# A change to a kernel

A Trainium2 kernel in raw Bass for eight cores. Each change is traced through the code before it is run; then its result is given, and at the end why.

## The inputs

From the reference program:

~~~python
D_MODEL = 1024
BATCH = 1
SEQ = 1024
DEPTH = 1
D_MIX = D_MODEL
ATTN_HEADS = 8
HEAD_DIM = 64
D_ATTN = ATTN_HEADS * HEAD_DIM
D_CONV = D_MIX - D_ATTN
CONV_GROUPS = 8
CONV_K = 31
DILATED_PATTERNS = ((128, 1), (512, 4), (2048, 16))
BLK = 128
D_FF = 2816
D_IN = 3 * D_ATTN + 2 * D_CONV
EPS = 1e-6
kernel_name = "hybrid_dilated_attn_conformer_conv_macaron"
_drawn_inputs = setup_inputs
def setup_inputs(seed: int = 0) -> dict:
    key = jax.random.key(seed)
    ks = jax.random.split(key, 20)
    L = DEPTH
    def nrm(k, shape, scale):
        return jax.random.normal(k, shape, jnp.float32) * scale
    def gain(k, shape):
        return 1.0 + 0.02 * jax.random.normal(k, shape, jnp.float32)
    return {
        "x": jax.random.normal(ks[0], (BATCH, SEQ, D_MODEL), jnp.float32),
        "ffn1_norm": gain(ks[1], (L, D_MODEL)),
        "ffn1_w_gate": nrm(ks[2], (L, D_MODEL, D_FF), D_MODEL ** -0.5),
        "ffn1_w_up": nrm(ks[3], (L, D_MODEL, D_FF), D_MODEL ** -0.5),
        "ffn1_w_down": nrm(ks[4], (L, D_FF, D_MODEL), D_FF ** -0.5),
        "mix_norm": gain(ks[5], (L, D_MODEL)),
        "w_in": nrm(ks[6], (L, D_MODEL, D_IN), D_MODEL ** -0.5),
        "q_norm": gain(ks[7], (L, HEAD_DIM)),
        "k_norm": gain(ks[8], (L, HEAD_DIM)),
        "conv_w": nrm(ks[9], (L, CONV_K, D_CONV), CONV_K ** -0.5),
        "conv_b": nrm(ks[10], (L, D_CONV), 0.02),
        "conv_ln_g": gain(ks[11], (L, D_CONV)),
        "conv_ln_b": nrm(ks[12], (L, D_CONV), 0.02),
        "w_out": nrm(ks[13], (L, D_MIX, D_MODEL), D_MIX ** -0.5),
        "ffn2_norm": gain(ks[14], (L, D_MODEL)),
        "ffn2_w_gate": nrm(ks[15], (L, D_MODEL, D_FF), D_MODEL ** -0.5),
        "ffn2_w_up": nrm(ks[16], (L, D_MODEL, D_FF), D_MODEL ** -0.5),
        "ffn2_w_down": nrm(ks[17], (L, D_FF, D_MODEL), D_FF ** -0.5),
    }
def setup_inputs(seed=0):
    import zlib
    import numpy as np
    out = dict(_drawn_inputs(seed))
    spreads = {}
    factors = {'ffn1_norm': 6.081,
     'mix_norm': 5.854,
     'q_norm': 8.0,
     'k_norm': 8.0,
     'conv_b': 29.312,
     'conv_ln_g': 47.432,
     'conv_ln_b': 56.912,
     'ffn2_norm': 7.826}
    for name, (base, spread) in spreads.items():
        noise = np.random.default_rng([zlib.crc32(name.encode()), seed]).standard_normal(out[name].shape)
        drawn = base * np.exp(spread * noise) if base else spread * noise
        out[name] = __import__('jax').numpy.asarray(drawn.astype(out[name].dtype))
    for name, factor in factors.items():
        out[name] = (out[name] * factor).astype(out[name].dtype)
    return out
~~~

## The kernel

This version passes the check below. Parts that the changes do not touch are left out, as marked.

~~~python
import concourse.bass as bass
from concourse import mybir
from contextlib import ExitStack
F32 = mybir.dt.float32
F32R = mybir.dt.float32r
ALU = mybir.AluOpType
ACT = mybir.ActivationFunctionType
AX = mybir.AxisListType
SBUF = 16512
P = 128
CORES = 8
D = 1024
SEQ = 1024
DT = D // P
FF = 2816
FT = FF // P
CHUNKS = FT // 2
HEADS, DH = 8, 64
# ... lines 19 to 39 left out
UNIT = 1024
FRONT, BACK = slice(0, UNIT // 2), slice(UNIT // 2, UNIT)
# ... lines 42 to 51 left out
    return U_FFN2 + (j if c == 0 else 6 * c - 2 + j)
def split_before(c):
    return min(max(6 * c + 5, 10), 6 * CHUNKS)
def next_units(c):
    return range(U_FFN2 + split_before(c), U_FFN2 + split_before(c + 1))
def down_unit(c, f):
# ... lines 58 to 70 stand in the diff
def pair_slot(k):
    return 2 * (k % 2)
def a22_slot(k):
    return 4 + k % 2
def sum_slot(k, i):
    return 6 + (4 * (k - PLAIN) + 4 + ("S2", "S1", "S3", "S4").index(i)) % 6
def half_slot(j):
    return 12 + 2 * (j % 3)
def product_count(k, name):
    return len(PRODUCTS) * (k - PLAIN) + PRODUCTS.index(name) + 1
def product_bank(k, name):
    return (product_count(k, name) - 1) % 4
def read_count(k, name):
    return len(READS) * (k - PLAIN) + READS.index(name) + 1
def down_order():
    order = []
    for c in range(CHUNKS):
        if c in (0, CHUNKS - 1):
            order += [(c, d, t) for t in range(2) for d in range(DT)]
        else:
            order += [(c, 4 * h + i, t) for h in range(2) for t in range(2) for i in range(4)]
# ... lines 92 to 112 stand in the diff
    return {block: n + 1 for n, block in enumerate(order)}
HI, LO = block_hi_order(), block_lo_order()
LANE_GATE, LANE_UP, LANE_HALF = 0, 2, 4
RAW_BASE = [16 * CHUNKS] * 2 + [16 + 32 * (CHUNKS - 1)] * 2 + [32 * len(range(i, FT, 3)) for i in range(3)] + [0] * 5
def half_done(j):
# ... lines 118 to 127 stand in the diff
H_UNIT = [3, 4, 0, 1, 2]
R_H, R_TMP = RAW, RAW + len(H_UNIT)
R_PLACE, IN_PLACE = R_TMP + 1, 2
RAW_SLOTS, SPLIT_SLOTS = R_PLACE + IN_PLACE, SPLIT + KH_FREED + XH_FREED
SPLIT_ORDER = [0, 3, 1, 2, 4, 5, 7, 6]
FREED_ORDER = ([SPLIT] + [SPLIT_ORDER[(U_WO - U_CONV + i) % SPLIT] for i in range(6)]
# ... lines 134 to 137 left out
def slot_tables():
    raw, split = [], []
    for n in range(UNITS):
# ... lines 141 to 144 left out
        elif m < 0:
# ... lines 146 to 173 left out
def build(nc, xT, stream, smalls, cols_in, ident_in, table_in, out):
    ctx = ExitStack()
    with ctx:
# ... lines 177 to 186 left out
        bh = at(101376, "bh", [P, BLOCKS, BLOCK], F32R)
        bl = at(138240, "bl", [P, BLOCKS, BLOCK], F32R)
        br = at(138240, "br", [P, BLOCKS, BLOCK])
# ... lines 190 to 225 left out
        def two(buf, slot):
            return buf[:, slot:slot + 2, :].rearrange("p a n -> p (a n)")
# ... lines 228 to 235 left out
        def raw_buf(n):
            r = RAW_OF[n]
            if r >= R_PLACE:
                return two(br, 2 * SPLIT_OF[n])
# ... lines 240 to 288 left out
        block_hi = sem("block_hi")
        block_lo = sem("block_lo")
        sums = sem("sums")
        t_raw = sem("t_raw")
        t1_diff = sem("t1_diff")
        products = sem("products")
# ... lines 295 to 298 left out
        act_lo = sem("act_lo")
        raw_in = [sem(f"raw_in{r}") for r in range(RAW_SLOTS)]
# ... lines 301 to 303 left out
        norms = {ph: {k: sem(f"{ph}_{k}") for k in
                      ("sq", "acc", "stat", "root", "inv", "kept", "spread", "scale", "along", "hi", "lo0", "lo1")}
                 for ph in ("ffn1", "proj")}
        g_done = [sem(f"g_done{t}") for t in range(2)]
        u_done = [sem(f"u_done{t}") for t in range(2)]
        g_read = [sem(f"g_read{t}") for t in range(2)]
        g_silu = [sem(f"g_silu{t}") for t in range(2)]
        g_scaled = [sem(f"g_scaled{t}") for t in range(2)]
        u_read = [sem(f"u_read{t}") for t in range(2)]
# ... lines 313 to 352 left out
        def wait_raw(eng, n):
            eng.wait_ge(raw_in[RAW_OF[n]], RAW_BASE[RAW_OF[n]] + 16 * sum(RAW_OF[m] == RAW_OF[n] for m in range(U_CONV, n + 1)))
        def wait_used(eng, n):
            if n < U_Q:
                eng.wait_ge(ca_done if n % 2 != U_CONV % 2 else cg_done, (n - U_CONV) // 2 + 1)
            elif n < U_K:
                eng.wait_ge(qs["done"], 1)
            elif n < U_V:
                eng.wait_ge(ks["done"], 2 * (n - U_K) + 2)
            elif n < U_WO:
                eng.wait_ge(v_done, KT)
            elif n < U_FFN2:
# ... lines 365 to 376 left out
        def add_squares(eng, ph, t, tiles=range(1, DT)):
            m, total, square = norms[ph], acc[ph][:, t, :], squares[ph]
# ... lines 379 to 389 left out
        def wait_gate_in(eng, k):
            eng.wait_ge(raw_in[LANE_GATE + k % 2], 16 * (k // 2 + 1))
        def wait_up_in(eng, k):
            eng.wait_ge(raw_in[LANE_UP + k % 2], 16 + 32 * (k // 2))
        @block.sync
        def _(sp):
            def load_unit(n):
                before = last_before(RAW_OF, n)
                if before is not None:
                    wait_lo(sp, before)
                elif RAW_OF[n] == R_TMP:
                    sp.wait_ge(ks["stat"], PAIRS)
                    sp.wait_ge(qs["lo"], 1)
                elif n >= U_FFN2:
                    sp.wait_ge(t_done, probs_before(RAW_OF[n]))
                elif n < U_CONV + IN_PLACE:
                    wait_product(sp, FT - 2, ("P2", "P7")[n - U_CONV])
                else:
                    wait_product(sp, FT - 1, "P4")
                sp.dma_start(raw_buf(n), stream[n, :, :]).then_inc(raw_in[RAW_OF[n]], 16)
            def load_a21(k):
                if k >= PLAIN + 2:
# ... lines 412 to 418 stand in the diff
                    wait_product(sp, k - 2, "P4")
                sp.dma_start(br[:, a22_slot(k), :], stream[gate_unit(k) + 1, :, BACK]).then_inc(raw_in[LANE_UP + k % 2], 16)
            def load_pair(k):
# ... lines 422 to 432 stand in the diff
            for n in range(2):
                sp.dma_start(br[:, UNIT_SLOT[n], :], stream[n, :, FRONT]).then_inc(front_in[n], 16)
            for t in range(2):
                for d in range(0, DT, 2):
                    if t == 0 and d == DT // 2:
                        for n in range(2):
                            sp.dma_start(br[:, UNIT_SLOT[n] + 1, :], stream[n, :, BACK]).then_inc(raw_in[(LANE_GATE, LANE_UP)[n]], 16)
                    sp.dma_start(h[:, d:d + 2, th(t)], xT[:, d:d + 2, th(t)]).then_inc(x_in[t][d // 2], 16)
                if t == 0:
                    sp.dma_start(cols[:, :], cols_in).then_inc(c_in, 16)
# ... lines 443 to 448 stand in the diff
                load_a21(k)
# ... lines 450 to 455 stand in the diff
                load_a22(k)
                load_half(k - 2)
            load_half(FT - 2)
            load_half(FT - 1)
            for n in range(U_CONV, UNITS):
                load_unit(n)
            for c in range(2):
                sp.wait_ge(out_ready, c + 1)
                sp.dma_start(out[:, c * 512:(c + 1) * 512], hq[:, c * 512:(c + 1) * 512]).then_inc(stored, 16)
            sp.wait_ge(stored, 32)
        @block.gpsimd
        def _(pool):
            def lo_part(n):
                pool.wait_ge(w_hi, n - U_CONV + 1)
                pool.tensor_tensor(split_buf(n, False), raw_buf(n), split_buf(n, True).bitcast(F32),
                                   ALU.subtract).then_inc(w_lo["pool"], 1)
            for k in range(PLAIN):
                for t in range(2):
                    pool.wait_ge(norms["ffn1"]["along"], t + 1)
                    pool.wait_ge(g_silu[t], k + 1)
                    pool.tensor_tensor(tmp[:, t, :], tmp[:, t, :], along[:, t, :], ALU.mult).then_inc(g_scaled[t], 1)
            pool.wait_ge(norms["proj"]["acc"], 14)
            lo_part(U_CONV + 6)
            lo_part(U_CONV + 7)
            for p in range(PAIRS):
                pool.wait_ge(norms["proj"]["along"], 1)
# ... lines 482 to 493 left out
        def _(act):
            def hi_part(n):
# ... lines 496 to 499 left out
                elif SPLIT_OF[n] > SPLIT:
                    act.wait_ge(o_done, PAIRS)
                elif n >= U_FFN2:
                    act.wait_ge(s_done, HEADS)
                elif n < U_CONV + IN_PLACE:
                    wait_product(act, FT - 2, ("P2", "P7")[n - U_CONV])
                elif n < U_CONV + 6:
                    wait_product(act, FT - 1, "P4")
                else:
                    act.wait_ge(down_done, half_done(FT - 3) if n == U_CONV + 6 else 16 * CHUNKS)
                nc.scalar.activation(split_buf(n, True), raw_buf(n), ACT.Copy).then_inc(w_hi, 1)
            def norm_hi(ph, t, d):
                m = norms[ph]
# ... lines 513 to 518 left out
                nc.scalar.activation(out_hi, h[:, d, th(t)], ACT.Copy, scale=consts[:, g:g + 1]).then_inc(m["hi"], 1)
            def square(ph, t, d):
                m = norms[ph]
# ... lines 522 to 526 left out
            def norm_root(ph, t):
                m, c = norms[ph], norm_columns(ph, t)
                act.wait_ge(m["stat"], t + 1)
                nc.scalar.activation(sm[:, c], ps[:, STAT_BANK[ph], c], ACT.Sqrt, bias=eps_col[:, 0:1]).then_inc(m["root"], 1)
            def norm_spread(ph, t):
                m = norms[ph]
                act.wait_ge(m["kept" if ph == "ffn1" else "inv"], t + 1)
                nc.scalar.activation((spread1 if ph == "ffn1" else spread)[:, t * 384:t * 384 + 384].rearrange("p (b c) -> p b c", c=P),
                                     sm[:, 3 * t:3 * t + 3].unsqueeze(2).to_broadcast([P, 3, P]), ACT.Copy).then_inc(m["spread"], 1)
            def norm_along(ph, t):
                m = norms[ph]
                act.wait_ge(m["scale"], t + 1)
                if ph == "proj":
                    act.wait_ge(g_scaled[t], 2 * FT - PLAIN)
                nc.scalar.activation(along[:, t, :], ps[:, SCALE_BANK[ph][t], 0:HALF], ACT.Copy).then_inc(m["along"], 1)
            act.wait_ge(const_ready, 1)
            nc.scalar.activation(eps_col[:, 1:2], eps_col[:, 0:1], ACT.Sqrt)
            for n in range(2):
                act.wait_ge(front_in[n], 16)
                nc.scalar.activation(bh[:, UNIT_SLOT[n], :], br[:, UNIT_SLOT[n], :], ACT.Copy).then_inc(block_hi, 1)
            act.wait_ge(g_in, 16)
            for d in range(DT):
                if d == 4:
                    for n in range(2):
                        act.wait_ge(raw_in[(LANE_GATE, LANE_UP)[n]], 16)
                        nc.scalar.activation(bh[:, UNIT_SLOT[n] + 1, :], br[:, UNIT_SLOT[n] + 1, :], ACT.Copy).then_inc(block_hi, 1)
# ... lines 553 to 556 left out
            for n in (2, 3):
                act.wait_ge(raw_in[(LANE_GATE, LANE_UP)[n % 2] + 1], 16)
                nc.scalar.activation(two(bh, UNIT_SLOT[n]), two(br, UNIT_SLOT[n]), ACT.Copy).then_inc(block_hi, 1)
            def silu_plain(k, t):
                act.wait_ge(g_read[t], k + 1)
                nc.scalar.activation(tmp[:, t, :], tmp[:, t, :], ACT.Silu).then_inc(g_silu[t], 1)
            def gate_hi_plain(k, t):
                act.wait_ge(u_read[t], k + 1)
                nc.scalar.activation(gated_hi(k, t), tmp[:, 2 + t, :], ACT.Copy).then_inc(act_hi, 1)
            def pair_hi(k):
                wait_gate_in(act, k)
                nc.scalar.activation(two(bh, pair_slot(k)), two(br, pair_slot(k)), ACT.Copy).then_inc(block_hi, 1)
            def a22_hi(k):
                wait_up_in(act, k)
                nc.scalar.activation(bh[:, a22_slot(k), :], br[:, a22_slot(k), :], ACT.Copy).then_inc(block_hi, 1)
            def sums_hi(k, group):
                first = {"s12": "S2", "s34": "S3"}[group]
                act.wait_ge(sums, 4 * (k - PLAIN) + {"s12": 2, "s34": 4}[group])
                nc.scalar.activation(two(bh, sum_slot(k, first)), two(br, sum_slot(k, first)), ACT.Copy).then_inc(block_hi, 1)
            def half_hi(j):
                act.wait_ge(raw_in[LANE_HALF + j % 3], 32 * (j // 3 + 1))
                nc.scalar.activation(two(bh, half_slot(j)), two(br, half_slot(j)), ACT.Copy).then_inc(block_hi, 1)
            def turned_hi_x(i, done):
                if i == X_T3:
                    act.wait_ge(norms["ffn1"]["acc"], 14)
                if i == X_T4:
                    act.wait_ge(norms["ffn1"]["stat"], 2)
# ... lines 584 to 589 stand in the diff
            norm_spread("ffn1", 0)
            square("ffn1", 1, 2)
            square("ffn1", 1, 3)
            norm_along("ffn1", 0)
            silu_plain(0, 0)
            for d in range(4, DT):
                square("ffn1", 1, d)
# ... lines 597 to 616 stand in the diff
            for k in range(PLAIN, FT):
                n = k - PLAIN + 1
                wait_product(act, k, "P1")
                if k == PLAIN:
                    act.wait_ge(act_lo, 2 * PLAIN)
                else:
                    act.wait_ge(gate_done, n - 1)
                nc.scalar.activation(tmp[:, 0, :], ps[:, product_bank(k, "P1"), 0:HALF], ACT.Copy).then_inc(p1_read, 1)
# ... lines 625 to 632 stand in the diff
                else:
                    half_hi(k)
                    hi_part(U_CONV)
                    hi_part(U_CONV + 1)
                for t in (1, 0):
                    act.wait_ge(g_scaled[t], 2 * k - PLAIN + 1)
# ... lines 639 to 642 left out
                nc.scalar.activation(kh[:, k % 4, :], kraw[:, k % 4, :], ACT.Copy).then_inc(act_hi, 1)
# ... lines 644 to 657 left out
            for p in range(PAIRS):
# ... lines 659 to 670 left out
                if p == 1:
                    norm_along("proj", 1)
                    act.wait_ge(hq_turned, 1)
                    act.wait_ge(norms["proj"]["acc"], 14)
                    nc.scalar.activation(hq[:, :], flat(ps, 4, D), ACT.Copy).then_inc(hq_ready, 1)
# ... lines 676 to 688 left out
            def k_spread(j):
# ... lines 690 to 694 left out
                nc.scalar.activation(spread[:, :].rearrange("p (b c) -> p b c", c=DH),
                                     sm[:, k_columns(j)].unsqueeze(2).to_broadcast([P, 2 * KT, DH]), ACT.Copy).then_inc(ks["spread"], 1)
            def k_hi(j):
                act.wait_ge(ks["norm"], j + 1)
                nc.scalar.activation(kh[:, j, :], h[:, j, :], ACT.Copy).then_inc(ks["hi"], 1)
            def v_out(n):
# ... lines 701 to 703 left out
                nc.scalar.activation(value_out(i, True), ps[rows, V_BANKS[n], :].rearrange("p (a n) -> p a n", n=P),
                                     ACT.Copy, scale=sm[rows, S_ROWS + i:S_ROWS + i + 1]).then_inc(v_hi, 1)
            def exponent(n):
                act.wait_ge(s_masked, n + 1)
                nc.scalar.activation(probs(n), probs(n), ACT.Exp, bias=sm[:, S_MAX + n:S_MAX + n + 1], scale=-1.0,
                                     accum_out=sm[:, S_SUM + n:S_SUM + n + 1]).then_inc(s_exp, 1)
            act.wait_ge(qs["done"], 1)
            act.wait_ge(norms["proj"]["inv"], 2)
            nc.scalar.activation(flat(tmp, 2, ATT), ps[:, 4, :], ACT.Square, scale=sm[:, S_ROWS + KT:S_ROWS + KT + 1]).then_inc(qs["sq"], 1)
# ... lines 713 to 715 left out
            nc.scalar.activation(sm[:, S_Q:S_Q + HEADS], sm[:, S_Q:S_Q + HEADS], ACT.Sqrt, bias=eps_col[:, 0:1],
                                 scale=1.0 / DH).then_inc(qs["root"], 1)
# ... lines 718 to 720 left out
            nc.scalar.activation(qh[:, :, :].rearrange("p a n -> p (a n)"), flat(tmp, 2, ATT), ACT.Copy).then_inc(qs["hi"], 1)
# ... lines 722 to 772 left out
            def gain_hi(d):
# ... lines 774 to 777 left out
                nc.scalar.activation(mh[:, d, :], gain_in(d), ACT.Copy, scale=consts[:, g:g + 1]).then_inc(n3["hi"], 1)
# ... lines 779 to 787 left out
            nc.scalar.activation(sm[:, S_N3 + 3:S_N3 + 4], sm[:, S_N3 + 2:S_N3 + 3], ACT.Sqrt, bias=eps_col[:, 0:1],
                                 scale=1.0 / D).then_inc(n3["root"], 1)
            def turned_hi(c):
# ... lines 791 to 793 left out
                nc.scalar.activation(qh[:, 2 * (c % 2):2 * (c % 2) + 2, :].rearrange("p a n -> p (a n)"),
                                     ps[:, 2 + c % 2, 0:256], ACT.Copy).then_inc(f2["hi"], 1)
            for c in range(CHUNKS):
# ... lines 797 to 807 left out
                nc.scalar.activation(ysq[:, 2 * (c % 2):2 * (c % 2) + 2, :].rearrange("p a n -> p (a n)"),
                                     ps[:, c % 2, 0:256], ACT.Silu, scale=sm[:, S_N3 + 4:S_N3 + 5]).then_inc(f2["silu"], 1)
            turned_hi(CHUNKS - 1)
        @block.vector
        def _(dve):
            def lo_part(n):
# ... lines 814 to 816 left out
                nc.vector.tensor_tensor(split_buf(n, False), raw_buf(n), split_buf(n, True).bitcast(F32),
                                        ALU.subtract).then_inc(w_lo["dve"], 1)
            def inverse(ph, t):
                m = norms[ph]
# ... lines 821 to 827 left out
            def norm_lo(ph, t, d):
                m, g = norms[ph], C_G[ph] + d
# ... lines 830 to 832 left out
                nc.vector.scalar_tensor_tensor(out=out_lo, in0=h[:, d, th(t)], scalar=consts[:, g:g + 1],
                                               in1=out_hi.bitcast(F32), op0=ALU.mult, op1=ALU.subtract).then_inc(m[f"lo{t}"], 1)
            nc.vector.memset(eps_col[:, 0:1], EPS).then_inc(const_ready, 1)
            nc.vector.memset(ones[:, :], 1.0 / ATT).then_inc(const_ready, 1)
            for n in range(2):
                s = UNIT_SLOT[n]
                dve.wait_ge(block_hi, HI["front", n])
                nc.vector.tensor_tensor(bl[:, s, :], br[:, s, :], bh[:, s, :].bitcast(F32), ALU.subtract).then_inc(block_lo, 1)
            dve.wait_ge(g_in, 16)
            for d in range(DT):
                if d == 4:
                    for n in range(2):
                        s = UNIT_SLOT[n] + 1
                        dve.wait_ge(block_hi, HI["back", n])
                        nc.vector.tensor_tensor(bl[:, s, :], br[:, s, :], bh[:, s, :].bitcast(F32), ALU.subtract).then_inc(block_lo, 1)
# ... lines 848 to 852 left out
            for n in (2, 3):
                s = UNIT_SLOT[n]
                dve.wait_ge(block_hi, HI["unit", n])
                nc.vector.tensor_tensor(two(bl, s), two(br, s), two(bh, s).bitcast(F32), ALU.subtract).then_inc(block_lo, 1)
            inverse("ffn1", 0)
            nc.vector.tensor_scalar(negqg[:, :], consts[:, C_QG:C_QG + 1], -(DH ** -0.5), None, ALU.mult)
            def scaled_gate(k, t):
                dve.wait_ge(norms["ffn1"]["along"], t + 1)
                dve.wait_ge(g_done[t], k + 1)
                if k:
                    dve.wait_ge(u_read[t], k)
                nc.vector.tensor_tensor(tmp[:, t, :], ps[:, 2 * t, 0:HALF], along[:, t, :], ALU.mult).then_inc(g_read[t], 1)
            def gate_product(k, t):
                dve.wait_ge(g_scaled[t], k + 1)
                dve.wait_ge(u_done[t], k + 1)
                if k:
                    dve.wait_ge(act_lo, 2 * (k - 1) + t + 1)
                nc.vector.tensor_tensor(tmp[:, 2 + t, :], tmp[:, t, :], ps[:, 2 * t + 1, 0:HALF], ALU.mult).then_inc(u_read[t], 1)
            def gated_rest(k, t):
                dve.wait_ge(act_hi, 2 * k + t + 1)
                nc.vector.tensor_tensor(gated_lo(k, t), tmp[:, 2 + t, :], gated_hi(k, t).bitcast(F32), ALU.subtract).then_inc(act_lo, 1)
# ... lines 874 to 878 left out
            def key_difference():
                nc.vector.tensor_tensor(xraw[:, X_T1, :, :], h[:, 0:4, th(1)], h[:, 0:4, th(0)], ALU.subtract).then_inc(t1_diff, 1)
            def key_gain():
                dve.wait_ge(t1_diff, 1)
                for d in range(4):
                    g = C_G["ffn1"] + d
                    nc.vector.tensor_scalar(xraw[:, X_T1, d, :], xraw[:, X_T1, d, :], consts[:, g:g + 1], None, ALU.mult).then_inc(t_raw, 1)
            def key_sum(i, minus, first, t):
                for d in range(4):
                    g = C_G["ffn1"] + first + d
                    dve.wait_ge(t_raw, (0 if i == X_T2 else 4) + d + 1)
                    nc.vector.scalar_tensor_tensor(out=xraw[:, i, d, :], in0=h[:, first + d, th(t)], scalar=consts[:, g:g + 1],
# ... lines 891 to 903 stand in the diff
                wait_gate_in(dve, k)
                dve.wait_ge(sums, 4 * (k - PLAIN) + 1)
                nc.vector.tensor_tensor(s2, s1, a11, ALU.subtract).then_inc(sums, 1)
            def s3_s4(k):
# ... lines 908 to 914 stand in the diff
                dve.wait_ge(sums, 4 * (k - PLAIN) + 2)
                nc.vector.tensor_tensor(s4, a12, s2, ALU.subtract).then_inc(sums, 1)
            def pair_lo(k):
                s = pair_slot(k)
                dve.wait_ge(block_hi, HI["pair", k])
                dve.wait_ge(sums, 4 * (k - PLAIN) + 4)
                nc.vector.tensor_tensor(two(bl, s), two(br, s), two(bh, s).bitcast(F32), ALU.subtract).then_inc(block_lo, 1)
            def a22_lo(k):
                s = a22_slot(k)
                dve.wait_ge(block_hi, HI["a22", k])
                dve.wait_ge(sums, 4 * (k - PLAIN) + 4)
                nc.vector.tensor_tensor(bl[:, s, :], br[:, s, :], bh[:, s, :].bitcast(F32), ALU.subtract).then_inc(block_lo, 1)
            def sums_lo(k, group):
                s = sum_slot(k, {"s12": "S2", "s34": "S3"}[group])
                dve.wait_ge(block_hi, HI[group, k])
                dve.wait_ge(sums, 4 * (k - PLAIN) + 4)
                nc.vector.tensor_tensor(two(bl, s), two(br, s), two(bh, s).bitcast(F32), ALU.subtract).then_inc(block_lo, 1)
            def half_lo(j):
                s = half_slot(j)
                dve.wait_ge(block_hi, HI["half", j])
                nc.vector.tensor_tensor(two(bl, s), two(br, s), two(bh, s).bitcast(F32), ALU.subtract).then_inc(block_lo, 1)
# ... lines 936 to 941 stand in the diff
            gate_product(0, 0)
            scaled_gate(1, 0)
# ... lines 944 to 977 stand in the diff
                bank = {name: ps[:, product_bank(k, name), 0:HALF] for name in PRODUCTS}
                wait_product(dve, k, "P6")
                dve.wait_ge(p1_read, n)
                if k > PLAIN:
                    dve.wait_ge(gate_done, n - 1)
                nc.vector.tensor_tensor(near_up, near_gate, bank["P6"], ALU.add).then_inc(product_read, 1)
                for q in parts[0]:
                    add_down(q)
                if k > PLAIN:
# ... lines 987 to 994 stand in the diff
                if new:
                    s3_s4(k + 1)
# ... lines 997 to 1005 stand in the diff
                for q in parts[1]:
                    add_down(q)
                wait_read(dve, k, "G1")
                nc.vector.tensor_tensor(far_gate, far_gate, along[:, 1, :], ALU.mult).then_inc(g_scaled[1], 1)
                if new:
                    sums_lo(k + 1, "s12")
                else:
                    half_lo(k)
# ... lines 1014 to 1017 left out
                if new:
                    sums_lo(k + 1, "s34")
# ... lines 1020 to 1030 left out
                if new:
                    a22_lo(k + 1)
# ... lines 1033 to 1039 left out
                wait_read(dve, k, "U0")
                if k >= 4:
                    dve.wait_ge(down_done, 16 * (k // 2 - 1))
                else:
                    dve.wait_ge(u_done[1], PLAIN)
                nc.vector.tensor_tensor(kraw[:, k % 4, :], flat(tmp, 0, KEYS), flat(tmp, 2, KEYS), ALU.mult).then_inc(gate_done, 1)
# ... lines 1046 to 1053 stand in the diff
                    act_rest(k)
                    for q in parts[3][2:]:
                        add_down(q)
            for q in range(16):
                add_down(16 * (CHUNKS - 1) + q)
                if 3 <= q < 3 + DT:
# ... lines 1060 to 1069 left out
            def conv_gate(p):
                dve.wait_ge(norms["proj"]["along"], 1)
# ... lines 1072 to 1088 left out
            def k_copy(j):
                dve.wait_ge(norms["proj"]["along"], 2)
# ... lines 1091 to 1094 left out
            def linear_unit(p):
                dve.wait_ge(sig_scaled, p + 1)
                dve.wait_ge(ca_done, p + 1)
                if p == 1:
                    dve.wait_ge(norms["proj"]["scale"], 2)
# ... lines 1100 to 1140 left out
            def k_lo(j):
                dve.wait_ge(ks["hi"], j + 1)
                nc.vector.tensor_tensor(kl[:, j, :], h[:, j, :], kh[:, j, :].bitcast(F32), ALU.subtract).then_inc(ks["lo"], 1)
            def v_rest(n):
# ... lines 1145 to 1147 left out
                nc.vector.scalar_tensor_tensor(out=value_out(i, False), in0=ps[rows, V_BANKS[n], :].rearrange("p (a n) -> p a n", n=P),
                                               scalar=sm[rows, S_ROWS + i:S_ROWS + i + 1], in1=value_out(i, True).bitcast(F32),
                                               op0=ALU.mult, op1=ALU.subtract).then_inc(v_lo, 1)
# ... lines 1151 to 1210 left out
            def head_lo(n):
# ... lines 1212 to 1214 left out
                nc.vector.tensor_tensor(ml[rows, p, :], ps[rows, 6 + p % 2, e * P:(e + 1) * P], mh[rows, p, :].bitcast(F32),
                                        ALU.subtract).then_inc(o_lo, 1)
# ... lines 1217 to 1223 left out
            for d in range(DT):
                dve.wait_ge(n3["hi"], d + 1)
                g = C_G["ffn2"] + d
                nc.vector.scalar_tensor_tensor(out=ml[:, d, :], in0=gain_in(d), scalar=consts[:, g:g + 1], in1=mh[:, d, :].bitcast(F32),
                                               op0=ALU.mult, op1=ALU.subtract).then_inc(n3["lo"], 1)
# ... lines 1229 to 1234 left out
            def turned_lo(c):
                s = slice(2 * (c % 2), 2 * (c % 2) + 2)
                dve.wait_ge(f2["hi"], c + 1)
                nc.vector.tensor_tensor(ql[:, s, :].rearrange("p a n -> p (a n)"), ps[:, 2 + c % 2, 0:256],
                                        qh[:, s, :].rearrange("p a n -> p (a n)").bitcast(F32), ALU.subtract).then_inc(f2["lo"], 1)
# ... lines 1240 to 1260 left out
        def _(pe):
# ... lines 1262 to 1265 left out
            def norm_stats(ph, t):
                m, bank = norms[ph], STAT_BANK[ph]
                pe.wait_ge(m["acc"], 7 * (t + 1))
                for b, o in enumerate(BOFF):
                    mm = nc.tensor.matmul(ps[:, bank, 3 * t + b:3 * t + b + 1], acc[ph][:, t, o:o + P], cols[:, 0:1], start=True, stop=True)
                if ph == "proj" and t == 1:
                    for b, o in enumerate(KOFF):
# ... lines 1273 to 1275 left out
            def norm_scales(ph, t):
                m = norms[ph]
                pe.wait_ge(m["spread"], t + 1)
                for b, o in enumerate(BOFF):
                    mm = nc.tensor.transpose(ps[:, SCALE_BANK[ph][t], o:o + P], (spread1 if ph == "ffn1" else spread)[:, t * 384 + b * P:t * 384 + (b + 1) * P], ident[:, :])
                mm.then_inc(m["scale"], 1)
# ... lines 1282 to 1290 left out
            def plain(n, t, d):
                s = slice(d % 4 * P, (d % 4 + 1) * P)
                slot = UNIT_SLOT[n] + d // 4
                return three(ps[:, 2 * t + n % 2, 0:HALF], bh[:, slot, s], bl[:, slot, s], x_plain(d, t, True), x_plain(d, t, False),
                             d == 0, d == DT - 1)
            pe.wait_ge(block_lo, LO["front", 1])
            for t in range(2):
                for d in range(DT):
                    if t == 0 and d == DT // 2:
                        pe.wait_ge(block_lo, LO["back", 1])
                    pe.wait_ge(norms["ffn1"][f"lo{t}"], d + 1)
                    for g in range(2):
                        mm = plain(g, t, d)
                        if d == DT - 1:
                            mm.then_inc((g_done if g == 0 else u_done)[t], 1)
# ... lines 1306 to 1310 left out
            for t in range(2):
                pe.wait_ge(g_read[t], 1)
                pe.wait_ge(block_lo, LO["unit", 2])
                for d in range(DT):
                    mm = plain(2, t, d)
                mm.then_inc(g_done[t], 1)
                if t == 0:
                    norm_stats("ffn1", 1)
                pe.wait_ge(u_read[t], 1)
                pe.wait_ge(block_lo, LO["unit", 3])
                for d in range(DT):
                    if t == 0 and d == DT // 2:
# ... lines 1323 to 1334 stand in the diff
                    pe.wait_ge(down_added, q - 3)
                for f in range(2):
                    slot = half_slot(j) + f
                    mm = three(ps[:, 4 + q % 4, 0:HALF], bh[:, slot, s], bl[:, slot, s], gated_hi(2 * c + f, t), gated_lo(2 * c + f, t),
                               f == 0, f == 1)
                mm.then_inc(down_done, 1)
            def product(k, name, slot, x):
                before = product_count(k, name) - 4
                if before <= 0:
                    pe.wait_ge((g_read[0], u_read[0], g_read[1], u_read[1])[before + 3], PLAIN)
# ... lines 1345 to 1350 left out
                if k == PLAIN and x >= X_T1:
                    pe.wait_ge(block_lo, LO["key", x])
                for d in range(4):
                    s = slice(d * P, (d + 1) * P)
                    mm = three(ps[:, product_bank(k, name), 0:HALF], bh[:, slot, s], bl[:, slot, s], xoh[:, x, d, :], xol[:, x, d, :],
# ... lines 1356 to 1359 left out
            for k in range(PLAIN, FT):
                parts = down_parts(k)
                pe.wait_ge(block_lo, LO["pair", k])
                product(k, "P1", pair_slot(k), X_B11)
                pe.wait_ge(block_lo, LO["s12", k])
                product(k, "P6", sum_slot(k, "S2"), X_T2)
                for q in parts[0]:
                    down(q)
                product(k, "P5", sum_slot(k, "S1"), X_T1)
                pe.wait_ge(block_lo, LO["s34", k])
                product(k, "P3", sum_slot(k, "S4"), X_B22)
# ... lines 1371 to 1373 left out
                product(k, "P7", sum_slot(k, "S3"), X_T3)
                for q in parts[2]:
                    down(q)
                pe.wait_ge(block_lo, LO["a22", k])
                product(k, "P4", a22_slot(k), X_T4)
# ... lines 1379 to 1383 left out
            for p in range(PAIRS):
# ... lines 1385 to 1388 left out
                if p == 0:
                    for d in range(DT):
                        pe.wait_ge(norms["proj"]["lo0"], d + 1)
# ... lines 1392 to 1402 left out
                else:
# ... lines 1404 to 1407 left out
                    if p == 2:
                        pe.wait_ge(norms["proj"]["along"], 1)
# ... lines 1410 to 1423 left out
            def k_tile(j):
# ... lines 1425 to 1430 left out
                pe.wait_ge(norms["proj"]["lo1"], 8)
# ... lines 1432 to 1438 left out
            def k_stats(j):
                pe.wait_ge(ks["sq"], j + 1)
                for b, o in enumerate(KOFF):
# ... lines 1442 to 1618 left out
def kernel(**inputs):
# ... lines 1620 to 1645 left out
    stream = np.ascontiguousarray(np.stack(units))
# ... lines 1647 to 1658 left out
    for core in range(CORES):
# ... lines 1660 to 1685 left out
    for core in range(CORES):
        res[0, queries[core]] = r.results[core]["out"]
    return res
~~~

## The check

Each version is built for the chip and then run in the instruction-level simulator with its race detector on. The run must end, and the outputs must be finite and agree with the reference within bounds. A version can fail by a data race, a semaphore race, a deadlock, NaN or inf, wrong values, a read of memory that it has not written, or a refusal by the build. The simulator fills memory that was never written with NaN and refuses most reads of bytes that still belong to an earlier tile. The race detector takes semaphore waits and drains, with what follows from them, as order. Queue order serves between TensorE's matmuls and transposes, except in the row-tile case below; on another engine it does not order a compute instruction's write after an earlier compute instruction's read, whatever the distance. It also counts as data races, when nothing orders them, two engines on one PSUM bank and 32-partition quadrant, reads included; two matmuls from different row tiles of one tiling mode into one bank and quadrant; and two Pool instructions in which different Q7 cores both read or both write the same 16 partitions, the cores being counted from each operand's start partition. A wait on an engine's compute instruction covers its earlier compute instructions. Most reads of SBUF or PSUM bytes last written under another tensor's name are refused, padding included.

## Change 1, to the kernel above

~~~diff
--- before.py
+++ after.py
@@ -58,13 +58,13 @@
     return U_FFN2 + (6 * c + 8 + f if c < CHUNKS - 1 else 6 * CHUNKS - 2 + f)
 RAW, SPLIT = 4, 8
 KH_FREED, XH_FREED = 2, 5
-PLAIN = 2
+PLAIN = 3
 PRODUCTS = ("P1", "P6", "P5", "P3", "P2", "P7", "P4")
 READS = ("V", "V2", "G1", "G0", "W", "U1", "U0")
 LAST_READ = {"P6": "V", "P2": "G0", "P5": "V2", "P7": "U1", "P3": "G1", "P4": "U0"}
 BLOCK = UNIT // 2
 BLOCKS = 18
-UNIT_SLOT = (0, 2, 6, 8)
+UNIT_SLOT = (0, 2, 6, 8, 0, 16)
 X_B11, X_B21, X_B22, X_T1, X_T2, X_T3, X_T4 = range(7)
 def gate_unit(k):
     return 6 * (k // 2) + 2 * (k % 2)
@@ -92,21 +92,21 @@
     return order
 DOWN_ORDER = down_order()
 def block_hi_order():
-    order = [("front", 0), ("front", 1), ("back", 0), ("back", 1), ("unit", 2), ("unit", 3), ("half", 0), ("half", 1), ("key", X_T2),
-             ("key", X_T1), ("pair", PLAIN), ("s12", PLAIN), ("s34", PLAIN), ("key", X_T3), ("key", X_T4), ("a22", PLAIN)]
+    order = [("front", 0), ("front", 1), ("back", 0), ("back", 1), ("unit", 2), ("unit", 3), ("unit", 4), ("unit", 5), ("key", X_T2),
+             ("half", 0), ("key", X_T1), ("half", 1), ("pair", PLAIN), ("s12", PLAIN), ("s34", PLAIN), ("key", X_T3), ("key", X_T4),
+             ("a22", PLAIN)]
     for k in range(PLAIN, FT):
         new = k + 1 < FT
         order += [("pair", k + 1), ("a22", k + 1)] if new else []
-        order += [("half", k - 1)] if k > PLAIN else []
+        order += [("half", k - 1)]
         order += [("s12", k + 1), ("s34", k + 1)] if new else [("half", k)]
     return {block: n + 1 for n, block in enumerate(order)}
 def block_lo_order():
-    order = [("front", 0), ("front", 1), ("back", 0), ("back", 1), ("unit", 2), ("unit", 3), ("half", 0), ("half", 1), ("key", X_T2),
-             ("pair", PLAIN), ("s12", PLAIN), ("key", X_T1), ("s34", PLAIN)]
+    order = [("front", 0), ("front", 1), ("back", 0), ("back", 1), ("unit", 2), ("unit", 3), ("unit", 4), ("unit", 5), ("half", 0),
+             ("half", 1), ("key", X_T2), ("pair", PLAIN), ("s12", PLAIN), ("key", X_T1), ("s34", PLAIN), ("key", X_T3), ("key", X_T4),
+             ("a22", PLAIN)]
     for k in range(PLAIN, FT):
-        if k == PLAIN:
-            order += [("key", X_T3), ("pair", k + 1), ("key", X_T4), ("a22", k), ("s12", k + 1), ("s34", k + 1), ("a22", k + 1)]
-        elif k + 1 < FT:
+        if k + 1 < FT:
             order += [("pair", k + 1), ("s12", k + 1), ("s34", k + 1), ("a22", k + 1), ("half", k - 1)]
         else:
             order += [("half", k - 1), ("half", k)]
@@ -118,10 +118,10 @@
     c, h = divmod(j, 2)
     return 16 * (c + 1) if c in (0, CHUNKS - 1) else 16 * c + 8 * h + 8
 def down_parts(k):
-    if k < PLAIN + 2:
+    if k < 4:
         return [range(0)] * 4
     first, parts = 16 * (k // 2 - 1) + 8 * (k % 2), []
-    for n in (0, 0, 4, 4) if k == PLAIN + 2 else (0, 1, 2, 5) if k == FT - 1 else (3, 3, 2, 0) if k % 2 else (0, 2, 3, 3):
+    for n in (0, 0, 4, 4) if k == 4 else (0, 1, 2, 5) if k == FT - 1 else (3, 3, 2, 0) if k % 2 else (0, 2, 3, 3):
         parts.append(range(first, first + n))
         first += n
     return parts
@@ -412,7 +412,7 @@
                     sp.wait_ge(sums, 4 * (k - 2 - PLAIN) + 3)
                     sp.wait_ge(block_hi, HI["a22", k - 2])
                 else:
-                    sp.wait_ge(block_hi, HI["unit", 3] if k % 2 else HI["back", 1])
+                    sp.wait_ge(block_hi, HI["unit", 3 if k % 2 else 5])
                 sp.dma_start(a21[:, k % 2, :], stream[gate_unit(k) + 1, :, FRONT]).then_inc(raw_in[LANE_UP + k % 2], 16)
             def load_a22(k):
                 if k >= PLAIN + 2:
@@ -422,11 +422,13 @@
                 if k >= PLAIN + 2:
                     wait_product(sp, k - 2, "P2")
                 else:
-                    sp.wait_ge((g_done, u_done)[k % 2][1], 1)
+                    sp.wait_ge((g_done, u_done)[k % 2][1], PLAIN if k > PLAIN else 1)
                 sp.dma_start(two(br, pair_slot(k)), stream[gate_unit(k), :, :]).then_inc(raw_in[LANE_GATE + k % 2], 16)
             def load_half(j):
                 if j >= 3:
                     sp.wait_ge(down_done, half_done(j - 3))
+                elif j == 2:
+                    sp.wait_ge(u_done[1], PLAIN)
                 for f in range(2):
                     sp.dma_start(br[:, half_slot(j) + f, :], stream[6 * (j // 2) + 4 + f, :, BACK if j % 2 else FRONT]).then_inc(raw_in[LANE_HALF + j % 3], 16)
             sp.dma_start(consts[:, :], smalls).then_inc(g_in, 16)
@@ -443,6 +445,11 @@
                     sp.dma_start(ident[:, :], ident_in).then_inc(c_in, 16)
             for n in (2, 3):
                 sp.dma_start(two(br, UNIT_SLOT[n]), stream[n, :, :]).then_inc(raw_in[(LANE_GATE, LANE_UP)[n % 2] + 1], 16)
+            sp.wait_ge(block_hi, HI["back", 1])
+            for i, part in enumerate((FRONT, BACK)):
+                sp.dma_start(br[:, UNIT_SLOT[5] + i, :], stream[gate_unit(2) + 1, :, part]).then_inc(raw_in[LANE_UP], 16)
+            sp.wait_ge(g_done[1], 1)
+            sp.dma_start(two(br, UNIT_SLOT[4]), stream[gate_unit(2), :, :]).then_inc(raw_in[LANE_GATE], 16)
             load_half(0)
             load_half(1)
             for k in (PLAIN, PLAIN + 1):
@@ -450,6 +457,7 @@
                 load_a22(k)
             load_pair(PLAIN)
             load_pair(PLAIN + 1)
+            load_half(2)
             for k in range(PLAIN + 2, FT):
                 load_a21(k)
                 load_pair(k)
@@ -584,6 +592,14 @@
                 act.wait_ge(*done)
                 nc.scalar.activation(xoh[:, i, :, :].rearrange("p a n -> p (a n)"), xraw[:, i, :, :].rearrange("p a n -> p (a n)"),
                                      ACT.Copy).then_inc(block_hi, 1)
+            def unit_hi(n):
+                if n == 4:
+                    act.wait_ge(g_done[1], 1)
+                    wait_gate_in(act, 2)
+                else:
+                    act.wait_ge(norms["ffn1"]["scale"], 2)
+                    wait_up_in(act, 2)
+                nc.scalar.activation(two(bh, UNIT_SLOT[n]), two(br, UNIT_SLOT[n]), ACT.Copy).then_inc(block_hi, 1)
             norm_root("ffn1", 0)
             square("ffn1", 1, 0)
             square("ffn1", 1, 1)
@@ -597,20 +613,27 @@
             norm_root("ffn1", 1)
             gate_hi_plain(0, 0)
             norm_spread("ffn1", 1)
-            half_hi(0)
+            unit_hi(4)
             norm_along("ffn1", 1)
             silu_plain(0, 1)
             silu_plain(1, 0)
-            half_hi(1)
-            turned_hi_x(X_T2, (t_raw, 8))
+            unit_hi(5)
             gate_hi_plain(0, 1)
             gate_hi_plain(1, 0)
             silu_plain(1, 1)
+            turned_hi_x(X_T2, (t_raw, 8))
+            half_hi(0)
+            gate_hi_plain(1, 1)
+            silu_plain(2, 0)
             turned_hi_x(X_T1, (t_raw, 4))
-            gate_hi_plain(1, 1)
+            half_hi(1)
             pair_hi(PLAIN)
+            silu_plain(2, 1)
             sums_hi(PLAIN, "s12")
             sums_hi(PLAIN, "s34")
+            act.wait_ge(u_done[1], PLAIN)
+            gate_hi_plain(2, 0)
+            gate_hi_plain(2, 1)
             turned_hi_x(X_T3, (t_raw, 12))
             turned_hi_x(X_T4, (t_raw, 16))
             a22_hi(PLAIN)
@@ -625,8 +648,7 @@
                 if k + 1 < FT:
                     pair_hi(k + 1)
                     a22_hi(k + 1)
-                if k > PLAIN:
-                    half_hi(k - 1)
+                half_hi(k - 1)
                 if k + 1 < FT:
                     sums_hi(k + 1, "s12")
                     sums_hi(k + 1, "s34")
@@ -891,13 +913,14 @@
                                                    in1=xraw[:, minus, d, :], op0=ALU.mult, op1=ALU.subtract).then_inc(t_raw, 1)
             def key_lo(i):
                 dve.wait_ge(block_hi, HI["key", i])
+                dve.wait_ge(t_raw, 16)
                 nc.vector.tensor_tensor(xol[:, i, :, :].rearrange("p a n -> p (a n)"), xraw[:, i, :, :].rearrange("p a n -> p (a n)"),
                                         xoh[:, i, :, :].rearrange("p a n -> p (a n)").bitcast(F32), ALU.subtract).then_inc(block_lo, 1)
             def s1_s2(k):
                 if k > PLAIN + 1:
                     wait_product(dve, k - 2, "P7")
                 elif k > PLAIN:
-                    dve.wait_ge(u_done[1], PLAIN)
+                    dve.wait_ge(u_done[1], 2)
                 wait_up_in(dve, k)
                 s1, s2, a11 = br[:, sum_slot(k, "S1"), :], br[:, sum_slot(k, "S2"), :], br[:, pair_slot(k), :]
                 nc.vector.tensor_tensor(s1, a21[:, k % 2, :], br[:, a22_slot(k), :], ALU.add).then_inc(sums, 1)
@@ -908,7 +931,7 @@
                 if k > PLAIN:
                     wait_product(dve, k - 1, "P5")
                 else:
-                    dve.wait_ge(g_done[1], PLAIN)
+                    dve.wait_ge(g_done[1], 2)
                 s2, s3, s4 = br[:, sum_slot(k, "S2"), :], br[:, sum_slot(k, "S3"), :], br[:, sum_slot(k, "S4"), :]
                 a11, a12 = br[:, pair_slot(k), :], br[:, pair_slot(k) + 1, :]
                 nc.vector.tensor_tensor(s3, a21[:, k % 2, :], a11, ALU.subtract).then_inc(sums, 1)
@@ -936,6 +959,10 @@
             def act_rest(k):
                 dve.wait_ge(act_hi, PLAIN + k + 1)
                 nc.vector.tensor_tensor(kl[:, k % 4, :], kraw[:, k % 4, :], kh[:, k % 4, :].bitcast(F32), ALU.subtract).then_inc(act_lo, 1)
+            def unit_lo(n):
+                slot = UNIT_SLOT[n]
+                dve.wait_ge(block_hi, HI["unit", n])
+                nc.vector.tensor_tensor(two(bl, slot), two(br, slot), two(bh, slot).bitcast(F32), ALU.subtract).then_inc(block_lo, 1)
             key_difference()
             scaled_gate(0, 0)
             add_squares(dve, "ffn1", 1)
@@ -944,34 +971,44 @@
             inverse("ffn1", 1)
             gated_rest(0, 0)
             key_gain()
-            half_lo(0)
             scaled_gate(0, 1)
+            unit_lo(4)
             key_sum(X_T2, X_T1, 4, 1)
             gate_product(0, 1)
             gate_product(1, 0)
-            half_lo(1)
+            unit_lo(5)
             gated_rest(0, 1)
             scaled_gate(1, 1)
             gated_rest(1, 0)
             key_sum(X_T3, X_T2, 0, 0)
+            gate_product(1, 1)
+            scaled_gate(2, 0)
+            half_lo(0)
+            gated_rest(1, 1)
             key_sum(X_T4, X_T2, 4, 0)
-            gate_product(1, 1)
-            gated_rest(1, 1)
+            gate_product(2, 0)
+            half_lo(1)
+            key_lo(X_T2)
+            s1_s2(PLAIN)
+            scaled_gate(2, 1)
+            s3_s4(PLAIN)
+            pair_lo(PLAIN)
+            sums_lo(PLAIN, "s12")
+            gate_product(2, 1)
+            gated_rest(2, 0)
+            gated_rest(2, 1)
             for q in range(16):
                 add_down(q)
                 if q == 1:
-                    key_lo(X_T2)
-                if q == 3:
-                    s1_s2(PLAIN)
-                if q == 5:
-                    s3_s4(PLAIN)
+                    key_lo(X_T1)
+                if q == 4:
+                    sums_lo(PLAIN, "s34")
                 if q == 7:
-                    pair_lo(PLAIN)
-                if q == 9:
-                    sums_lo(PLAIN, "s12")
-                if q == 11:
-                    key_lo(X_T1)
-            sums_lo(PLAIN, "s34")
+                    key_lo(X_T3)
+                if q == 10:
+                    key_lo(X_T4)
+                if q == 12:
+                    a22_lo(PLAIN)
             for k in range(PLAIN, FT):
                 n, new, parts = k - PLAIN + 1, k + 1 < FT, down_parts(k)
                 near_gate, far_gate, near_up, far_up = (tmp[:, i, :] for i in range(4))
@@ -987,8 +1024,6 @@
                     act_rest(k - 1)
                 if new:
                     s1_s2(k + 1)
-                if k == PLAIN:
-                    key_lo(X_T3)
                 wait_product(dve, k, "P5")
                 wait_read(dve, k, "V")
                 nc.vector.tensor_tensor(far_up, near_up, bank["P5"], ALU.add).then_inc(product_read, 1)
@@ -997,9 +1032,6 @@
                     pair_lo(k + 1)
                 else:
                     half_lo(k - 1)
-                if k == PLAIN:
-                    key_lo(X_T4)
-                    a22_lo(PLAIN)
                 wait_product(dve, k, "P3")
                 wait_read(dve, k, "V2")
                 nc.vector.tensor_tensor(far_gate, far_up, bank["P3"], ALU.add).then_inc(product_read, 1)
@@ -1046,8 +1078,7 @@
                 if new:
                     for q in parts[3]:
                         add_down(q)
-                    if k > PLAIN:
-                        half_lo(k - 1)
+                    half_lo(k - 1)
                 else:
                     for q in parts[3][:2]:
                         add_down(q)
@@ -1323,12 +1354,23 @@
                         norm_scales("ffn1", 1)
                     mm = plain(3, t, d)
                 mm.then_inc(u_done[t], 1)
+            for t in range(2):
+                pe.wait_ge(g_read[t], 2)
+                pe.wait_ge(block_lo, LO["unit", 4])
+                for d in range(DT):
+                    mm = plain(4, t, d)
+                mm.then_inc(g_done[t], 1)
+                pe.wait_ge(u_read[t], 2)
+                pe.wait_ge(block_lo, LO["unit", 5])
+                for d in range(DT):
+                    mm = plain(5, t, d)
+                mm.then_inc(u_done[t], 1)
             def down(q):
                 c, d, t = DOWN_ORDER[q]
                 j, s = 2 * c + d // 4, slice(d % 4 * P, (d % 4 + 1) * P)
                 pe.wait_ge(block_lo, LO["half", j])
                 if c == 0:
-                    pe.wait_ge(act_lo, 2 * (PLAIN - 1) + t + 1)
+                    pe.wait_ge(act_lo, 3 + t)
                 else:
                     pe.wait_ge(act_lo, PLAIN + 2 * c + 2)
                 if q >= 4:
~~~

### Trace

1. Hunks in order.
- `PLAIN` 2→3. It feeds `product_count`, `product_bank`, `sum_slot`, `read_count` and Pool's plain loop. `UNIT_SLOT` gains slots 0 and 16.
- `block_hi_order`, `block_lo_order`: units 4 and 5 added, halves and keys moved.
- `down_parts`: literals 4 in place of `PLAIN + 2`.
- SP: new waits in `load_a21`, `load_pair`, `load_half`; loads of units 5 and 4; explicit `load_half(2)`.
- ACT: `unit_hi`, third plain tile, unconditional `half_hi(k - 1)`.
- DVE: `t_raw` wait in `key_lo`, literal 2 in the `s1_s2`/`s3_s4` waits, `unit_lo`, new order, and key/a22 work moved into the `add_down` loop.
- PE: plain matmuls of units 4 and 5, `act_lo` at `3 + t`.
- `SPLIT_ORDER`, `load_unit` and `hi_part` are not changed.

2. Do the block counters match the issue order? ACT issues unit4=7, unit5=8, T2=9, half0=10, T1=11, half1=12, pair3=13, s12=14, s34=15, T3=16, T4=17, a22=18, as in the table. DVE issues unit4=7, unit5=8, half0=9, half1=10, T2=11, pair3=12, s12=13, T1=14, s34=15, T3=16, T4=17, a22=18, as in the table. At k=21 both end with half 20, half 21. Closed.

3. Do the DMA lane counts agree?
- `raw_in[0]`: back of unit 0 gives 16, unit 4 gives 32; `wait_gate_in(2)` wants 32, and `load_pair(4)` makes 48.
- `raw_in[2]`: 16, then two parts of unit 5 give 48; `wait_up_in(2)` wants 48.
- `load_a21(4)` waits `HI["unit", 5]`, which follows ACT's wait for 48, so no later increment can fill that count.
- `load_a21(3)` waits `HI["unit", 3]`.
- The totals per lane stay equal to `RAW_BASE`: 11 gate loads per lane. Closed.

4. Are the new plain slots safe? `bl` and `br` both sit at 138240, so a remainder replaces its raw block. Unit 4 takes slots 0-1 after `g_done[1]` reaches 1, when both t passes of unit 0 are finished. Pair 4 takes 0-1 after `g_done[1]` reaches 3. Half 2 takes 16-17 after `u_done[1]` reaches 3. The ACT write of bh 16-17 also waits `norms["ffn1"]["scale"]` at 2. Whether another tensor lies under br 16-17 early on is in lines left out.

5. Is there a deadlock in the plain phase?
- `unit_hi(4)` needs `g_done[1] >= 1`. PE reaches that before stats 1, which ACT has already awaited in `norm_root("ffn1", 1)`.
- PE's unit 4, t=0 needs `g_read[0] >= 2` and LO 7; DVE issues both without needing unit 4's result.
- `scaled_gate(2, 1)` needs `g_done[1] >= 3`; PE needs `g_read[1] >= 2` and `u_read[0] >= 2`, both earlier on DVE.
- `silu_plain(2, 1)` precedes `sums_hi(..., "s12")`, and `scaled_gate(2, 1)` precedes `sums_lo(..., "s12")`.
- `gate_product(2, 1)` needs `act_lo >= 4`, from `gated_rest(1, 1)` before it. Closed.

6. PSUM: `plain(4, t)` writes bank 2t after `g_read[t] >= 2`, and `plain(5, t)` writes bank 2t+1 after `u_read[t] >= 2`. For k=3 the products take banks 0, 1, 2, 3 behind `g_read[0]`, `u_read[0]`, `g_read[1]`, `u_read[1]` at 3. The Trainium skill's PSUM page asks for a guard per bank and quadrant; these waits provide it.

7. Down and h: `down` for c=0 needs `act_lo` 3 or 4, gated tiles (1,0) and (1,1). For c=1, `PLAIN + 2c + 2` = 7 = 6 plain remainders plus k=3. DVE passes `t_raw >= 16` in `key_lo(X_T2)` before the first `add_down`, so all `key_sum` reads of h are complete. Closed.

8. First sum slots, from `6 + (4*(k-3) + 4 + idx) % 6`: k=3 gives S2=10, S1=11, S3=6, S4=7. Slots 6-7 held unit 2, freed at `g_done[1] >= 2`. k=4 gives 8, 9, 10, 11. Slots 8-9 held unit 3, freed at `u_done[1] >= 2`, and 10-11 are freed by `wait_product(dve, k - 1, "P5")`. k=5 gives 6, 7, 8, 9, with `wait_product(dve, k - 2, "P7")` before 6-7. The rotation itself holds.

9. Does the tail rotation still fit the units loaded behind it? With `PLAIN` 2, k=20 gave 76 % 6 = 4, so S2=10, S1=11, S3=6, S4=7, and k=21 gave S2=8, S1=9, S3=10, S4=11. With `PLAIN` 3, k=20 gives 72 % 6 = 0, so S2=6, S1=7, S3=8, S4=9, and k=21 gives 76 % 6 = 4, so S2=10, S1=11, S3=6, S4=7.

The in-place units use `return two(br, 2 * SPLIT_OF[n])`, with `SPLIT_ORDER = [0, 3, 1, 2, 4, 5, 7, 6]`. The body of `slot_tables` is left out, but the waits fit that order. The first unit takes slots 0-1 (pair 20) after P2 of k=20. The second takes 2*3 = slots 6-7 after P7 of k=20, which was old S3/S4 of k=20. The next four wait P4 of k=21, and the last two go to the half slots behind `down_done`. So `U_CONV + 1` lands in slots 6-7.

10. Who owns slots 6-7 when that load runs? `s3_s4(21)` writes br 6-7 during DVE iteration k=20, `sums_lo(21, "s34")` then writes bl 6-7, and PE reads them in `product(k, "P3", sum_slot(k, "S4"), X_B22)` and `product(k, "P7", sum_slot(k, "S3"), X_T3)` at k=21. SP's `load_unit(U_CONV + 1)` waits only `wait_product(sp, FT - 2, ("P2", "P7")[n - U_CONV])`, P7 of k=20.

Does an earlier SP wait cover it? `load_half(21)` waits `half_done(18)` = 16*9+8 = 152. `down_parts(20)` covers q 144..151, so 152 is reached inside k=20. Nothing earlier on SP reaches P7 of k=21. The DMA write of br 6-7 is therefore unordered with PE's P3 and P7 reads at k=21.

ACT has the same gap: after `half_hi(21)`, `hi_part(U_CONV + 1)` waits P7 of k=20 and the new raw data, then writes bh 6-7, which P7 of k=21 still reads.

11. Last-k bank: P4 of k=21 moves from bank 3 to (133-1) % 4 = 0. Its effect on the projection code is in lines left out.

12. Weighing: the plain phase, counters and lanes close. The fault met is at the tail. The sum-slot rotation shifted by four while the second in-place projection unit still goes to slots 6-7 behind P7 of k=20. No wait orders those writes with k=21's reads, on any schedule. If they land early the values are spoiled too, but the race detector should report first. The forecast is a data race on br/bl/bh slots 6-7.

Verdict before the run: it fails with a data race (chance of passing: 5 in 100).

### Result

The version failed with a data race.

~~~text
RaceCondition: Single-core race (core 0)
READ(bl_56) without proper synchronization with prior op WRITE(br_57) that updates raw_in11 to 16, but this READ only waited on raw_in11 >= 0. The prior op is SDMA packets on HWDGE queue of SP (qSPDynamicHW) engines 0,1,2,3,4,5,6,7,8,9,10,11,12,13,14,15 (#122 on engine 0).
Prior Instruction I-309 :  SP DMACopy wait:S[products]>=125 out=[dt.float32@br_57_set+3072:[[9216, 128], [1, 1024]]] in=[dt.float32@in_stream_set+8781824:[[1024, 128], [1, 1024]]] queue=qSPDynamicHW mode=Copy oob_is_err=True cce_op=AluOpType.bypass single_packet=False ant_dge_precooked=True  update:S[raw_in11]+=16
Current Instruction I-7546 :  PE Matmult out=[dt.float32@ps_set+512:[[4096, 128], [1, 352]]] in=[dt.float32r@xoh_50_set+2816:[[9856, 128], [1, 352]], dt.float32r@bl_56_set+3584:[[9216, 128], [1, 128]]] start_tensor_calc=False stop_tensor_calc=False tile_size=(128, 128) tile_position=(0, 0) 
~~~

## Trying a fix

Step 10 found this fault. `br_57_set+3072` is slots 6-7, source 8781824 is unit `U_CONV + 1`, and `products>=125` is P7 of k=20; PE I-7546 reads `bl` slot 7 for P3 of k=21. SP and ACT both have to wait for P7 of k=21.

~~~diff
--- before.py
+++ after.py
@@ -404,5 +404,5 @@
                     sp.wait_ge(t_done, probs_before(RAW_OF[n]))
                 elif n < U_CONV + IN_PLACE:
-                    wait_product(sp, FT - 2, ("P2", "P7")[n - U_CONV])
+                    wait_product(sp, FT - 2 + n - U_CONV, ("P2", "P7")[n - U_CONV])
                 else:
                     wait_product(sp, FT - 1, "P4")
@@ -511,5 +511,5 @@
                     act.wait_ge(s_done, HEADS)
                 elif n < U_CONV + IN_PLACE:
-                    wait_product(act, FT - 2, ("P2", "P7")[n - U_CONV])
+                    wait_product(act, FT - 2 + n - U_CONV, ("P2", "P7")[n - U_CONV])
                 elif n < U_CONV + 6:
                     wait_product(act, FT - 1, "P4")
~~~

The first in-place unit keeps its wait for P2 of k=20; the second now waits for count 132, after PE's last reads of slots 6-7. ACT has already issued `p1_read` and both last halves when it blocks, and P7 of k=21 needs only DVE's `V` beyond those, so no cycle shows. The remaining risk is a hidden fault in the left-out projection code, since the last product banks have rotated. Passing is more likely than not. Chance of passing: 68 in 100.

The patched version passed the check.

The run confirms that the moved waits order the load and ACT's write after k=21's reads; the patched version was not run on a chip. The patch cures the fault and gives up both writes' overlap with k=21's products up to P7; only P4 of k=21 can still overlap them. "Needs only DVE's `V`" is too narrow: PE also waits for `LO["s34", k]`, from k=20. Swapping 3 and 4 in `SPLIT_ORDER`, slots 8-9, is another place, untested. Neither hunk was tested alone. If `hi_part` waits for the new raw data, as step 10 reads its left-out lines, SP's later wait already orders ACT's write after P7 of k=21, so the ACT hunk may be redundant and "both have to wait" need not mean two changed waits.

## Why change 1 failed

The deciding rule comes from the check: a write to slots that PE still reads needs a wait that covers the last read. Before the change, P7 of k=20 was the last reader of slots 6-7, because k=21 kept its sums in slots 8-11, so the unchanged waits were enough.

A chip is exposed too (not run): the wait in the code allows the load to overwrite remainders that k=21 still needs.

The trace in hindsight. The trace's forecast was right; steps 9 and 10 decided it and hold. The result confirms step 9's inference that `U_CONV + 1` lands in slots 6-7, which rested on the left-out body of `slot_tables`. Step 10's second gap, ACT's write of bh 6-7, was not named by the message; the patched version closes it with the same later wait. Steps 4 and 11 left doubts on left-out lines; the pass shows that the checker met no fault there, since neither spot changed in the patched version.

To carry over. When a constant that offsets a rotating slot formula changes, recompute the slots of the last iterations as well as the first, and compare them with every later load whose wait names a fixed last reader.
